# A change to a kernel

A Trainium2 kernel in Tile. Each change is traced through the code before it is run; then its result is given, and at the end why.

## The inputs

From the reference program:

~~~python
D_MODEL = 1024
BATCH = 1
SEQ = 1024
DEPTH = 2
CHUNK = 64
EPS = 1e-6
GMLP_BLOCK = 128
A_HEADS = 4
A_WIDTH = D_MODEL // 2
A_HEAD_DIM = A_WIDTH // A_HEADS
POOL_WINDOWS = (2, 4, 8, 16)
B_GROUPS = len(POOL_WINDOWS)
B_WIDTH = D_MODEL // 2
B_GROUP_DIM = B_WIDTH // B_GROUPS
AB_IN_WIDTH = 2 * A_WIDTH + B_WIDTH
AB_OUT_WIDTH = A_WIDTH + B_WIDTH
RWKV_HEAD_DIM = 64
RWKV_HEADS = D_MODEL // RWKV_HEAD_DIM
DECAY_RANK = max(32, round(1.8 * D_MODEL ** 0.5 / 32) * 32)
AAA_RANK = max(32, round(1.8 * D_MODEL ** 0.5 / 32) * 32)
MV_RANK = max(32, round(1.3 * D_MODEL ** 0.5 / 32) * 32)
GATE_RANK = max(32, round(0.6 * D_MODEL ** 0.8 / 32) * 32)
GN_EPS = 64e-5
FFN_HIDDEN = ((8 * D_MODEL // 3 + 255) // 256) * 256
N_EVEN = (DEPTH + 1) // 2
N_ODD = DEPTH // 2
kernel_name = "hybrid_gmlp_pool_rwkv7_stream_encoder"
~~~

The reference program's inputs, by name, type and shape:

~~~text
x: float32 [1, 1024, 1024]
mix_norm: float32 [2, 1024]
ffn_norm: float32 [2, 1024]
final_norm: float32 [1024]
ab_w_in: float32 [1, 1024, 1536]
ab_w_out: float32 [1, 1024, 1024]
sgu_gain: float32 [1, 512]
sgu_w_s: float32 [1, 4, 128, 128]
sgu_bias: float32 [1, 4, 128]
pool_w: float32 [1, 4, 128, 128]
pool_scale: float32 [1, 512]
rwkv_mu: float32 [1, 6, 1024]
rwkv_w_r: float32 [1, 1024, 1024]
rwkv_w_k: float32 [1, 1024, 1024]
rwkv_w_v: float32 [1, 1024, 1024]
rwkv_w_o: float32 [1, 1024, 1024]
rwkv_w0: float32 [1, 1024]
rwkv_w1: float32 [1, 1024, 64]
rwkv_w2: float32 [1, 64, 1024]
rwkv_a0: float32 [1, 1024]
rwkv_a1: float32 [1, 1024, 64]
rwkv_a2: float32 [1, 64, 1024]
rwkv_g1: float32 [1, 1024, 160]
rwkv_g2: float32 [1, 160, 1024]
rwkv_k_k: float32 [1, 1024]
rwkv_k_a: float32 [1, 1024]
rwkv_r_k: float32 [1, 16, 64]
rwkv_ln_w: float32 [1, 1024]
rwkv_ln_b: float32 [1, 1024]
rwkv_v0: float32 [0, 1024]
rwkv_v1: float32 [0, 1024, 32]
rwkv_v2: float32 [0, 32, 1024]
ffn_w_gate: float32 [2, 1024, 2816]
ffn_w_up: float32 [2, 1024, 2816]
ffn_w_down: float32 [2, 2816, 1024]
~~~

## The kernel

This version passes the check below. Parts that the changes do not touch are left out, as marked.

~~~python
import math
from contextlib import ExitStack
import concourse.bass as bass
import concourse.tile as tile
from concourse import mybir
from concourse.masks import make_identity
from concourse._compat import with_exitstack
F32 = mybir.dt.float32
F32R = mybir.dt.float32r
AF = mybir.ActivationFunctionType
ALU = mybir.AluOpType
PSUM = bass.MemoryType.PSUM
DRAM = bass.MemoryType.DRAM
P = 128
D = 1024
T = 1024
KT = D // P
HT = 512
NF = 2816 // P
EPS = 1e-6
GN_EPS = 64e-5
DEC = math.exp(-0.5)
WINS = (2, 4, 8, 16)
STOP = None
RATIO = 1.2
N0B = 1
N1A = 6
# ... lines 28 to 35 left out
):
    nc = tc.nc
    act, dve, pool, pe, sp = nc.scalar, nc.vector, nc.gpsimd, nc.tensor, nc.sync
    x = x.flatten_outer_dims()
    out = out.flatten_outer_dims()
    def open_pool(**kw):
        es = ExitStack()
        return es.enter_context(tc.tile_pool(reuse_waits="tile", **kw)), es
    def bc(ap, shape):
        return ap.to_broadcast(shape)
    const = ctx.enter_context(tc.tile_pool(name="const", bufs=1, side="left"))
    wst = ctx.enter_context(tc.tile_pool(name="wst", bufs=3, side="left"))
    dram = ctx.enter_context(tc.tile_pool(name="dram", bufs=1, space=DRAM))
    ident = const.tile([P, P], F32, name="ident")
    make_identity(nc, ident)
    ones = const.tile([P, P], F32, name="ones")
    pool.memset(ones, 1.0)
    onesd = const.tile([P, 1], F32, name="onesd")
    pool.memset(onesd, 1.0 / D)
    mhalf = const.tile([P, 16], F32, name="mhalf")
    pool.memset(mhalf, -0.5)
    C_MIX, C_FFN, C_MU, C_W0, C_A0, C_KK, C_KA, C_RK, C_LNB = 0, 16, 32, 80, 88, 96, 104, 112, 120
    vec = const.tile([P, P], F32, name="vec")
    vec2 = const.tile([P, 8], F32, name="vec2")
    omv = const.tile([P, P], F32, name="omv")
    hfv = const.tile([P, 16], F32, name="hfv")
    def col(c):
        return vec[:, c : c + 1]
    plan, raws, ready, pos = [], {}, {}, [0]
    acts, dests = set(), {}
    def push(key, parts, view=lambda t: t, dest=None):
        plan.append((key, parts, view, dest))
    def load_at(i):
        if i >= len(plan) or i in raws or (plan[i][0][0] in acts and plan[i][0][0] not in dests):
            return
        raw = wst.tile([P, D], F32, tag="raw", name="raw")
        for dst, src in plan[i][1]:
            act.dma_start(dst(raw), src)
        raws[i] = raw
    def whl():
        return wst.tile([P, D], F32R, tag="whi", name="whi"), wst.tile([P, D], F32R, tag="wlo", name="wlo")
    def split_at(i):
# ... lines 78 to 82 left out
        key, _, view, dest = plan[i]
        raw = raws[i]
# ... lines 85 to 87 left out
        hi, lo = (dest or whl)()
        split(view(raw), view(hi), view(lo))
        ready[i] = hi, lo
    def take(key):
        i = pos[0]
        assert plan[i][0] == key, (plan[i][0], key)
        pos[0] += 1
        split_at(i)
        load_at(i + 1)
        if i + 1 in raws:
            load_at(i + 2)
        if plan[i][3] != "raw":
            split_at(i + 1)
        return ready.pop(i)
    def split(src, hi, lo, eng=None):
        act.activation(hi, src, AF.Copy)
        (eng or dve).tensor_tensor(out=lo, in0=src, in1=hi.bitcast(F32), op=ALU.subtract)
    def colblk(w, m, n=P):
        return [(
            lambda raw: raw.rearrange("p (k m) -> p k m", m=P)[:, :, :n],
            w[:, m : m + n].rearrange("(k p) m -> p k m", p=P),
        )]
    def rowblk(w, r0, n=P):
        return [(lambda raw: raw[:n], w[r0 : r0 + n, :])]
    def kpair(w, kp, c0):
        return [(
            lambda raw: raw.rearrange("p (k m) -> p k m", k=2),
            w[kp * 256 : (kp + 1) * 256, c0 : c0 + 512].rearrange("(k p) m -> p k m", p=P),
        )]
    def v3(t):
        return t.rearrange("p (k m) -> p k m", m=P)
    w_in, w_out_ = ab_w_in[0], ab_w_out[0]
    ORD_Z = [11, 10, 9, 8]
    for h in range(2):
        for kp in range(4):
# ... lines 123 to 128 left out
    GROUPS = [list(range(a, min(a + 3, 18))) for a in range(0, 18, 3)] + [[18, 19], [20, 21]]
    def ffn_events(groups):
        for gi, g in enumerate(groups):
            for f in g:
                if gi == 0 or f != g[0]:
                    yield "g", f
                yield "u", f
            if gi + 1 < len(groups):
                yield "g", groups[gi + 1][0]
            yield "d", g
    def push_ffn(l, h, groups=GROUPS):
        for kind, f in ffn_events(groups):
            if kind == "g":
                push(("g", l, h, f), colblk(ffn_w_gate[l], f * P))
            elif kind == "u":
                push(("u", l, h, f), colblk(ffn_w_up[l], f * P))
            else:
                for ff in f:
                    push(("d", l, h, ff), rowblk(ffn_w_down[l], ff * P), dest=lambda: dests["d"]())
    def push_proj(h):
        push(("wa1", h), [
            (lambda raw: v3(raw)[:, :, 0:64], rwkv_w1[0].rearrange("(k p) m -> p k m", p=P)),
            (lambda raw: v3(raw)[:, :, 64:128], rwkv_a1[0].rearrange("(k p) m -> p k m", p=P)),
        ], dest="raw")
        push(("wa2", h), [(lambda raw: raw[0:64], rwkv_w2[0]), (lambda raw: raw[64:128], rwkv_a2[0])],
             dest=lambda: dests["wa2"]())
        push(("g1", h), colblk(rwkv_g1[0], 0))
        push(("g1b", h), colblk(rwkv_g1[0], 128, 32), lambda t: v3(t)[:, :, :32])
        push(("g2", h), rowblk(rwkv_g2[0], 0))
        push(("g2b", h), rowblk(rwkv_g2[0], 128, 32), lambda t: t[:32])
        for m in range(8):
            push(("k", h, m), colblk(rwkv_w_k[0], m * P))
            push(("r", h, m), colblk(rwkv_w_r[0], m * P))
        for cb in range(2):
            for kp in range(4):
                push(("v", h, cb, kp), kpair(rwkv_w_v[0], kp, cb * 512))
    def push_act(key, src):
        acts.add(key)
        for i in range(4):
            push((key, i), [(lambda raw: raw.rearrange("p (k t) -> p k t", k=2), src[:, 2 * i : 2 * i + 2, :])],
                 dest=lambda i=i: dests[key](i))
    def push_o(h):
        push_act(("y", h), y_d[h])
        for m in range(8):
            push(("o", h, m), colblk(rwkv_w_o[0], m * P))
    G0B = GROUPS[:N0B], GROUPS[N0B:]
    G1A = GROUPS[:N1A], GROUPS[N1A:]
    y_d = [dram.tile([P, KT, HT], F32, name=f"y_d{h}") for h in range(2)]
    n0_d = dram.tile([P, KT, HT], F32, name="n0_d")
    n1_d = dram.tile([P, KT, HT], F32, name="n1_d")
    push_ffn(0, 0)
    push_ffn(0, 1, G0B[0])
    push_proj(0)
    push_act("n0", n0_d)
    push_ffn(0, 1, G0B[1])
    push_o(0)
    push_proj(1)
    push_act("n1", n1_d)
    push_ffn(1, 0, G1A[0])
    push_o(1)
    push_ffn(1, 0, G1A[1])
    push_ffn(1, 1)
    nt = ctx.enter_context(tc.tile_pool(name="nt", bufs=1, side="left"))
    ha_pool, ha_es = open_pool(name="ha", bufs=1, side="left")
    hb_pool, hb_es = open_pool(name="hb", bufs=1, side="left")
    hB = hb_pool.tile([P, KT, HT], F32, name="hB")
    hA = ha_pool.tile([P, KT, HT], F32, name="hA")
    H = [hA, hB]
    h_d = {(h, i): dram.tile([P, KT, HT], F32, name=f"h_d{h}{i}") for h in range(2) for i in range(2)}
    psum = {}
    def open_psum(name, tags):
        es = ExitStack()
        pl = es.enter_context(tc.tile_pool(name=name, bufs=1, space=PSUM, reuse_waits="tile"))
        psum["pool"], psum["tags"] = pl, tags
        return es
    def pst(tag):
        t, n = psum["tags"][tag]
        return psum["pool"].tile([P, HT], F32, tag=t, bufs=n, name=t)
    def mmt():
        return pst("mm")
    def auxt():
        return pst("aux")
    DENSE = {"mm": ("mm", 5), "aux": ("aux", 3)}
    MIXED = {"mm": ("mm", 3), "aux": ("sm", 3), "sm": ("sm", 3)}
    PROJ = {"mm": ("mm", 3), "aux": ("aux", 4), "bo": ("bo", 1)}
    ps_es = open_psum("psd0", DENSE)
    def hsl(h):
        return slice(h * HT, (h + 1) * HT)
    def mm3(o, whi, wlo, xhi, xlo, first, last):
        pe.matmul(o, whi, xhi, start=first, stop=False)
        pe.matmul(o, whi, xlo, start=False, stop=False)
        pe.matmul(o, wlo, xhi, start=False, stop=last)
    def rsqrt(t):
        pool.tensor_tensor(out=t, in0=t, in1=mhalf[:, : t.shape[1]], op=ALU.pow)
    def norm_scale(h):
        acc = nt.tile([P, HT], F32, tag="nacc", bufs=1, name="nacc")
        act.activation(acc, H[h][:, 0, :], AF.Square)
        for k in range(1, KT):
            sq = nt.tile([P, HT], F32, tag="nsq", bufs=2, name="nsq")
# ... lines 228 to 232 left out
        rs = nt.tile([P, 4], F32, tag="nrs", bufs=1, name="nrs")
        dve.tensor_scalar(out=rs, in0=st[:, 0:4], scalar1=EPS, scalar2=None, op0=ALU.add)
        rsqrt(rs)
        dg = nt.tile([P, 4, P], F32, tag="nsq", bufs=2, name="ndg")
# ... lines 237 to 242 left out
    def act_tiles(pool_):
        return [pool_.tile([P, KT, HT], F32R, tag=t, name=t) for t in ("ahi", "alo")]
    def norm_split(h, c0, pool_=None, spill=None):
        b = norm_scale(h)
        if pool_ is not None:
            hi, lo = act_tiles(pool_)
        for k in range(KT):
            hn = nt.tile([P, HT], F32, tag="nsq", bufs=2, name="hn")
            dve.scalar_tensor_tensor(
                out=hn, in0=H[h][:, k, :], scalar=col(c0 + k), in1=b, op0=ALU.mult, op1=ALU.mult
            )
            if pool_ is not None:
                split(hn, hi[:, k, :], lo[:, k, :])
            if spill is not None:
                sp.dma_start(spill[:, k, :], hn)
        return (hi, lo) if pool_ is not None else None
    def stream_act(key, pool_):
        tiles = act_tiles(pool_)
        dests[key] = lambda i: [t[:, 2 * i : 2 * i + 2, :].rearrange("p k t -> p (k t)") for t in tiles]
        for i in range(4):
            take((key, i))
        return tiles
    def dense(o, whi, wlo, xhi, xlo):
        wh, wl = v3(whi), v3(wlo)
        for k in range(KT):
            mm3(o, wh[:, k, :], wl[:, k, :], xhi[:, k, :], xlo[:, k, :], k == 0, k == KT - 1)
    def residual(m, h, o):
        dve.tensor_tensor(out=H[h][:, m, :], in0=H[h][:, m, :], in1=o, op=ALU.add)
    for tt in range(8):
        xt = wst.tile([P, D], F32, tag="raw", name="xt")
# ... lines 273 to 284 left out
        if tt == 0:
            vrow = wst.tile([P, D], F32, tag="raw", name="vrow")
            vl = vrow[:, :P]
            def ld(c, src, n):
                act.dma_start(vl[c : c + n], src)
            ld(C_MIX, mix_norm.rearrange("l (k p) -> (l k) p", p=P), 16)
# ... lines 291 to 310 left out
    actp, actp_es = open_pool(name="act0", bufs=2, side="right")
    l0, l0_es = open_pool(name="l0", bufs=1, side="right")
    wsT = l0.tile([P, 4, P], F32, name="wsT")
    pw = l0.tile([P, 4, P], F32, name="pw")
    bsb = l0.tile([P, 4, P], F32, name="bsb")
    ws = wst.tile([P, D], F32, tag="raw", name="ws")
# ... lines 317 to 324 left out
    tcnt = l0.tile([P, 16], F32, name="tcnt")
# ... lines 326 to 328 left out
    hn = [norm_split(h, C_MIX, actp) for h in range(2)]
    vt = [l0.tile([P, HT], F32, tag="vz", bufs=8, name="vt") for _ in range(8)]
    vss = l0.tile([P, 8], F32, name="vss")
    for h in range(2):
        ops = [mmt() for _ in range(4)]
        for kp in range(4):
# ... lines 335 to 344 left out
        for j in range(4):
            act.activation(vt[h * 4 + j], ops[j], AF.Gelu)
            sq = nt.tile([P, HT], F32, tag="nsq", bufs=2, name="vsq")
# ... lines 348 to 354 left out
    mx = l0.tile([P, 4, T], F32, name="mx")
# ... lines 356 to 369 left out
    for m in ORD_Z:
# ... lines 371 to 373 left out
        prev = None
        for h in range(2):
            zq = l0.tile([P, HT], F32, tag="vz", bufs=8, name="zq")
# ... lines 377 to 379 left out
            zp = l0.tile([P, 16 + HT], F32, tag="zp", bufs=3, name="zp")
# ... lines 381 to 387 left out
            while w < win:
                n = l0.tile([P, 16 + HT], F32, tag="zw", bufs=2, name="zw")
# ... lines 390 to 404 left out
    for m in range(4):
        whi, wlo = take(("in", m))
        for h in range(2):
            o = mmt()
            dense(o, whi, wlo, *hn[h])
            u = l0.tile([P, HT], F32, tag="u", bufs=2, name="u")
            act.activation(u, o, AF.Gelu)
            dve.tensor_tensor(out=mx[:, m, hsl(h)], in0=mx[:, m, hsl(h)], in1=u, op=ALU.mult)
    ys = []
    for h in range(2):
        hi = actp.tile([P, KT, HT], F32R, tag="ahi", name="yhi")
        lo = actp.tile([P, KT, HT], F32R, tag="alo", name="ylo")
# ... lines 417 to 421 left out
    KORD = (4, 5, 6, 7, 0, 1, 2, 3)
    def out_block(w, xs, h, m, kord):
        wh, wl = v3(w[0]), v3(w[1])
        o = mmt()
        for i, k in enumerate(kord):
            mm3(o, wh[:, k, :], wl[:, k, :], xs[0][:, k, :], xs[1][:, k, :], i == 0, i == KT - 1)
        residual(m, h, o)
# ... lines 429 to 433 left out
    def dump(h):
        for j in range(4):
            tt = h * 4 + j
            for q in range(2):
                o = auxt()
                for jj in range(4):
                    pe.transpose(o[:, jj * P : (jj + 1) * P], H[h][:, q * 4 + jj, j * P : (j + 1) * P], ident)
                ot = wst.tile([P, D], F32, tag="raw", name="ot")
                dve.tensor_copy(ot[:, :512], o)
                sp.dma_start(out[tt * P : (tt + 1) * P, q * 512 : (q + 1) * 512], ot[:, :512])
    def fin_all():
        for e in pools[::-1]:
            e.close()
# ... lines 447 to 451 left out
    def ffn(l, h, hn, fp, groups=GROUPS):
        dests["d"] = lambda: (fp.tile([P, D], F32R, tag="wdhi", bufs=3, name="wdhi"),
                              fp.tile([P, D], F32R, tag="wdlo", bufs=3, name="wdlo"))
        sg, hid = {}, {}
        for kind, f in ffn_events(groups):
            if kind == "g":
                wg = take(("g", l, h, f))
                o = mmt()
                dense(o, *wg, *hn)
                sg[f] = fp.tile([P, HT], F32, tag="sg", bufs=2, name="sg")
                act.activation(sg[f], o, AF.Silu)
                yield
            elif kind == "u":
                wu = take(("u", l, h, f))
                o = mmt()
                dense(o, *wu, *hn)
                s = sg.pop(f)
                dve.tensor_tensor(out=s, in0=s, in1=o, op=ALU.mult)
                hi = fp.tile([P, HT], F32R, tag="hidhi", bufs=3, name="hidhi")
                lo = fp.tile([P, HT], F32R, tag="hidlo", bufs=3, name="hidlo")
                act.activation(hi, s, AF.Copy)
                dve.tensor_tensor(out=lo, in0=s, in1=hi.bitcast(F32), op=ALU.subtract)
                hid[f] = (hi, lo)
                yield
            else:
                wd = {}
                for ff in f:
                    wd[ff] = take(("d", l, h, ff))
                for m in range(KT):
                    o = mmt()
                    ms = slice(m * P, (m + 1) * P)
                    for i, ff in enumerate(f):
                        mm3(o, wd[ff][0][:, ms], wd[ff][1][:, ms], *hid[ff], i == 0, i == len(f) - 1)
                    residual(m, h, o)
                    yield
    def drive(dense_gen, side_gen=None, ratio=1.0):
        due = 0.0
        for _ in dense_gen:
            due += ratio
            while side_gen is not None and due >= 1.0:
                due -= 1.0
                if next(side_gen, "end") == "end":
                    side_gen = None
        if side_gen is not None:
            for _ in side_gen:
                pass
    NCH = T // 64
    ar_d = [dram.tile([8, P, 8, 2, 64], F32, name=f"ar_d{h}") for h in range(2)]
    bk_d = [dram.tile([8, P, 8, 2, 64], F32, name=f"bk_d{h}") for h in range(2)]
    v_d = [dram.tile([HT, D], F32, name=f"v_d{h}") for h in range(2)]
    g_d = [dram.tile([P, KT, HT], F32, name=f"g_d{h}") for h in range(2)]
    x1_d = [dram.tile([8, 2, 32, 8, 32], F32, name=f"x1_d{h}") for h in range(2)]
    xt_d = [dram.tile([8, 2, 2, 32, 8, 32], F32, name=f"xt_d{h}") for h in range(2)]
    at_d = [dram.tile([8, P, HT], F32, name=f"at_d{h}") for h in range(2)]
    pct = const.tile([P, NCH, 8], F32, name="pct")
    bon = const.tile([P, 8, 16], F32, name="bon")
    hlast = const.tile([P, KT, 1], F32, name="hlast")
    def c64(t):
        return t.rearrange("p (c t) -> p c t", t=64)
    def dense2(o, whi, wlo, xs, n=P):
        wh, wl = v3(whi), v3(wlo)
        for k in range(KT):
            mm3(o, wh[:, k, :n], wl[:, k, :n], xs[k][0], xs[k][1], k == 0, k == KT - 1)
    def sigm(dst, th):
        pool.tensor_scalar(out=dst, in0=th, scalar1=0.5, scalar2=0.5, op0=ALU.mult, op1=ALU.add)
    def project(h, last_h_pool):
        ep, ep_es = open_pool(name=f"ep{h}", bufs=1, side="right")
        np_, np_es = open_pool(name=f"np{h}", bufs=1, side="right")
        def tmp(tag, bufs=1, shape=None, dt=F32):
            return ep.tile(shape or [P, HT], dt, tag=tag, bufs=bufs, name=tag)
        hn1 = np_.tile([P, KT, 1 + HT], F32, name="hn1")
# ... lines 523 to 531 left out
        if h == 0:
            pool.tensor_copy(hlast, hn1[:, :, HT : HT + 1])
        if h == 0:
            sp.dma_start(h_d[0, 0], H[0])
        else:
            sp.dma_start(h_d[1, 1], H[1])
        last_h_pool.close()
        rp, rp_es = open_pool(name=f"rp{h}", bufs=1, side="right")
        def xpair():
            return (rp.tile([P, HT + 2], F32R, tag="xhi", bufs=16, name="xhi"),
                    rp.tile([P, HT + 2], F32R, tag="xlo", bufs=16, name="xlo"))
        w2 = tmp("w2hi", 1, [P, D], F32R), tmp("w2lo", 1, [P, D], F32R)
        w2hi, w2lo = w2
        dests["wa2"] = lambda: w2
        raw = take(("wa1", h))
# ... lines 547 to 558 left out
        for k in range(KT):
            xh, xl = xpair()
            split(hn1[:, k, :], xh[:, : 1 + HT], xl[:, : 1 + HT], pool if k % 2 else dve)
            for (wh, wl), c0 in ((wcur, 1), (wprv, 0)):
                sl = slice(c0, c0 + HT)
# ... lines 564 to 570 left out
        def mix(i):
            res = []
            for k in range(KT):
                c = C_MU + 8 * i + k
                t = tmp("mixt", 2)
                act.activation(t, hn1[:, k, 1:], AF.Identity, scale=omv[:, c : c + 1])
                dve.scalar_tensor_tensor(
                    out=t, in0=hn1[:, k, 0:HT], scalar=col(c), in1=t, op0=ALU.mult, op1=ALU.add
                )
                hi, lo = xpair()
                split(t, hi[:, :HT], lo[:, :HT], pool if k % 2 else dve)
                res.append((hi[:, :HT], lo[:, :HT]))
            return res
# ... lines 584 to 591 left out
        xs = mix(5)
# ... lines 593 to 605 left out
        for m in range(KT):
# ... lines 607 to 611 left out
            act.activation(t, o, AF.Copy)
            sp.dma_start(g_d[h][:, m, :], t)
        xk = mix(2)
        xr = mix(0)
        bo = pst("bo")
        iats, prev = {}, None
        def interact(p, ar, bk):
            oa = auxt()
            for c in range(8):
                for r in range(2):
                    pe.matmul(
                        oa[rows[r], c * 64 : (c + 1) * 64], bk[rows[r], c, 0, :], ar[rows[r], c, 0, :],
                        start=True, stop=True,
                    )
            at = tmp("kkn", 2)
            act.activation(at, oa, AF.Copy)
            if p % 4 == 0:
                iats[0] = tmp("iat", 1, [P, 32, 32])
            sp.dma_start(at_d[h][p], at)
            for r in range(2):
                for q in range(2):
                    b0 = ((p % 4 * 2 + r) * 2 + q) * 8
                    sp.dma_start(
                        iats[0][b0 : b0 + 8],
                        c64(at_d[h][p])[r * 64 + q * 32 : r * 64 + q * 32 + 32, :, q * 32 : q * 32 + 32].rearrange(
                            "s c t -> c s t"
                        ),
                    )
        def bonus(p, kt):
            for j in range(4):
                pe.matmul(
                    bo[:, j * 16 + 2 * p : j * 16 + 2 * p + 2], kt[:, j * P : (j + 1) * P], ind2, start=True, stop=True
                )
        def late(p, ar, bk, kt):
            interact(p, ar, bk)
            bonus(p, kt)
            if p % 4 == 3:
                invert(h, p - 3, iats[0], tmp)
        for p in range(KT):
            ms = slice(p * P, (p + 1) * P)
            wk = take(("k", h, p))
            o = mmt()
            dense2(o, *wk, xk)
            kt = tmp("k", 2)
            sq = tmp("kkn", 2)
            act.activation(sq, o, AF.Square, scale=col(C_KK + p))
            act.activation(kt, o, AF.Copy)
# ... lines 659 to 682 left out
            o = mmt()
            dense2(o, *wr, xr)
            rb = auxt()
            for j in range(4):
# ... lines 687 to 715 left out
        xs = mix(3)
        for cb in range(2):
            os_ = [(mmt, auxt)[(j + 2 * cb) // 2 % 2]() for j in range(4)]
            for kp in range(4):
                whi, wlo = take(("v", h, cb, kp))
                whi, wlo = (w.rearrange("p (k m) -> p k m", k=2) for w in (whi, wlo))
                for kk in range(2):
                    k = 2 * kp + kk
                    for j in range(4):
                        sl = slice(j * P, (j + 1) * P)
                        pe.matmul(os_[j], xs[k][0][:, sl], whi[:, kk], start=(k == 0), stop=False)
                        pe.matmul(os_[j], xs[k][0][:, sl], wlo[:, kk], start=False, stop=False)
                        pe.matmul(os_[j], xs[k][1][:, sl], whi[:, kk], start=False, stop=(k == KT - 1))
            for j in range(4):
                t = tmp("mixt", 2)
                act.activation(t, os_[j], AF.Copy)
                sp.dma_start(v_d[h][j * P : (j + 1) * P, cb * 512 : (cb + 1) * 512], t)
        rp_es.close()
        np_es.close()
        ep_es.close()
    def invert(h, p0, iat, tmp):
        xi = tmp("xi", 1, [P, 32, 32])
        xf = xi.rearrange("p i c -> p (i c)")
        pool.memset(xf, 0.0)
        pool.memset(xf[:, 0:1024:33], 1.0)
        for j in range(31):
            n = 31 - j
            t = tmp("it", 1, [P, 256])[:, : n * (j + 1)].rearrange("p (i c) -> p i c", c=j + 1)
            sh = [P, n, j + 1]
            dve.tensor_tensor(
                out=t, in0=bc(iat[:, j, j + 1 : 32].unsqueeze(2), sh), in1=bc(xi[:, j, 0 : j + 1].unsqueeze(1), sh),
                op=ALU.mult,
            )
            xs = xi[:, j + 1 : 32, 0 : j + 1]
            dve.tensor_tensor(out=xs, in0=xs, in1=t, op=ALU.add)
        xti = tmp("xti", 1, [P, 32, 32])
        dve.tensor_copy(xti, xi.rearrange("p i c -> p c i"))
        for pj in range(4):
            for r in range(2):
                for q in range(2):
                    b0 = ((pj * 2 + r) * 2 + q) * 8
                    if q == 0:
                        sp.dma_start(x1_d[h][:, r, :, p0 + pj, :], xi[b0 : b0 + 8])
                    sp.dma_start(xt_d[h][:, r, q, :, p0 + pj, :], xti[b0 : b0 + 8])
    rows = [slice(0, 64), slice(64, 128)]
    W = {}
    def b8(t):
        return bc(t.unsqueeze(1), [P, 8, 64])
    gm = const.tile([P, P], F32, name="gm")
# ... lines 765 to 771 left out
    state_d = const.tile([P, 8, 64], F32, name="state_d")
    pool.memset(state_d, 0.0)
    yps = {}
    def recur(h, wp):
        def wt(tag, bufs, shape):
            return wp.tile(shape, F32, tag=tag, bufs=bufs, name=tag)
        def smt():
            return pst("sm").rearrange("p (a b) -> p a b", b=64)
# ... lines 780 to 782 left out
        S = [state_d]
        def prod(lhs, rhs):
            o = smt()
            for p in range(8):
                for r in range(2):
                    pe.matmul(o[rows[r], p, :], lhs(r, p), rhs(r, p), start=True, stop=True)
            return o
        def prep(c):
# ... lines 791 to 798 left out
            XT = wt("XT", 2, [P, 8, 64])
            x1 = wt("x1", 2, [P, 8, 32])
            for r in range(2):
                for q in range(2):
                    b0 = r * 64 + q * 32
                    sp.dma_start(XT[b0 : b0 + 32, :, q * 32 : q * 32 + 32], xt_d[h][c, r, q])
                sp.dma_start(x1[r * 64 : r * 64 + 32], x1_d[h][c, r])
                pool.memset(XT[r * 64 + 32 : r * 64 + 64, :, 0:32], 0.0)
            yield
            gt = wt("gt", 2, [P, 8, 2, P])
# ... lines 809 to 861 left out
        def chain(c):
# ... lines 863 to 865 left out
            Q = wt("Q", 1, [P, 8, 64])
# ... lines 867 to 886 left out
            if c % 2 == 0:
                ypair[0] = psum["pool"].tile([P, 2, 8, 64], F32, tag="y", bufs=1, name="yp")
# ... lines 889 to 897 left out
        def post(jj):
            yp = ypair[0]
            j = h * 4 + jj
            gch = wt("gch", 1, [P, 8, P])
            sp.dma_start(gch, g_d[h][:, :, jj * P : (jj + 1) * P])
            vch = wt("vch", 1, [P, 8, 2, 64])
            sp.dma_start(vch, v_d[h][jj * P : (jj + 1) * P, :].rearrange("t (p r d) -> t p r d", r=2, d=64))
            st = wt("st", 1, [P, 2, 8, 6])
            for r in range(2):
                for p in range(8):
                    dve.bn_stats(out=st[:, r, p, :], in_=yp[:, r, p, :])
            sts = st.rearrange("p a b s -> p (a b) s")
            mean, dm, var = (wt(n, 1, [P, 16]) for n in ("mean", "dm", "var"))
            me, mo, ve, vo = (sts[:, :, i] for i in (1, 4, 2, 5))
            dve.tensor_tensor(out=mean, in0=me, in1=mo, op=ALU.add)
            dve.tensor_tensor(out=dm, in0=me, in1=mo, op=ALU.subtract)
            dve.tensor_tensor(out=var, in0=ve, in1=vo, op=ALU.add)
            dve.scalar_tensor_tensor(out=dm, in0=dm, scalar=16.0, in1=dm, op0=ALU.mult, op1=ALU.mult)
            dve.tensor_tensor(out=var, in0=var, in1=dm, op=ALU.add)
            dve.tensor_scalar(out=var, in0=var, scalar1=1.0 / 64, scalar2=GN_EPS, op0=ALU.mult, op1=ALU.add)
            rsqrt(var)
            dve.scalar_tensor_tensor(out=mean, in0=mean, scalar=-0.5, in1=var, op0=ALU.mult, op1=ALU.mult)
            yield
            ysb = wt("ysb", 1, [P, 8, 2, 64])
            for r in range(2):
                for p in range(8):
                    i = r * 8 + p
                    act.activation(
                        ysb[:, p, r, :], yp[:, r, p, :], AF.Identity, scale=var[:, i : i + 1], bias=mean[:, i : i + 1]
                    )
            yield
            yf, vf = (t.rearrange("t p r d -> t (p r d)") for t in (ysb, vch))
            pool.tensor_tensor(out=yf, in0=yf, in1=lnw, op=ALU.mult)
            v16 = vch.rearrange("t p r d -> t (p r) d")
            pool.tensor_tensor(out=v16, in0=v16, in1=bc(bon[:, j, :].unsqueeze(2), [P, 16, 64]), op=ALU.mult)
            pool.tensor_tensor(out=yf, in0=yf, in1=vf, op=ALU.add)
            yield
            for q in range(2):
                o = pst("sm").rearrange("p (a b) -> p a b", b=P)
                for i in range(4):
                    pe.transpose(o[:, i, :], yf[:, (q * 4 + i) * P : (q * 4 + i + 1) * P], ident)
                for i in range(4):
                    m = q * 4 + i
                    dve.scalar_tensor_tensor(
                        out=gch[:, m, :], in0=o[:, i, :], scalar=col(C_LNB + m), in1=gch[:, m, :],
                        op0=ALU.add, op1=ALU.mult,
                    )
                yield
            sp.dma_start(y_d[h][:, :, jj * P : (jj + 1) * P], gch)
        yield from prep(0)
        for c in range(8):
# ... lines 949 to 951 left out
            if c % 2 == 1:
                yield from post(c // 2)
    def out_proj(h, actp):
        ys = stream_act(("y", h), actp)
        yield
        for m in range(KT):
            out_block(take(("o", h, m)), ys, h, m, range(KT))
            yield
    def final(h):
        for j in range(4):
            tt = h * 4 + j
            os_ = []
            ss = nt.tile([P, 2], F32, tag="fss", bufs=2, name="fss")
            for q in range(2):
                o = auxt()
                os_.append(o)
                for jj in range(4):
                    pe.transpose(o[:, jj * P : (jj + 1) * P], H[h][:, q * 4 + jj, j * P : (j + 1) * P], ident)
                sq = nt.tile([P, HT], F32, tag="nsq", bufs=2, name="fsq")
                act.activation(sq, o, AF.Square, accum_out=ss[:, q : q + 1])
            dve.tensor_tensor(out=ss[:, 0:1], in0=ss[:, 0:1], in1=ss[:, 1:2], op=ALU.add)
            dve.tensor_scalar(
                out=ss[:, 0:1], in0=ss[:, 0:1], scalar1=1.0 / D, scalar2=EPS, op0=ALU.mult, op1=ALU.add
            )
            rsqrt(ss[:, 0:1])
            ot = wst.tile([P, D], F32, tag="raw", name="ot")
            for q in range(2):
                cs = slice(q * 512, (q + 1) * 512)
                dve.scalar_tensor_tensor(
                    out=ot[:, cs], in0=os_[q], scalar=ss[:, 0:1], in1=fgb[:, cs], op0=ALU.mult, op1=ALU.mult
                )
            sp.dma_start(out[tt * P : (tt + 1) * P, :], ot)
    def reload(pool_, h, src):
        H[h] = pool_.tile([P, KT, HT], F32, tag="h", name="h")
        sp.dma_start(H[h], src)
    a, a_es = open_pool(name="act0a", bufs=1, side="right")
    f, f_es = open_pool(name="ffn0", bufs=1, side="right")
    b, b_es = open_pool(name="act0b", bufs=1, side="left")
    hnA = norm_split(0, C_FFN, a)
    drive(ffn(0, 0, hnA, f))
    hnB = norm_split(1, C_FFN, b, n0_d)
    drive(ffn(0, 1, hnB, f, G0B[0]))
    sp.dma_start(h_d[1, 0], H[1])
    for e in (b_es, hb_es, f_es, a_es, ps_es):
        e.close()
    ps_es = open_psum("psp0", PROJ)
    project(0, ha_es)
    ps_es.close()
    ps_es = open_psum("psm0", MIXED)
    hb_pool, hb_es = open_pool(name="hb1", bufs=1, side="left")
    wp, wp_es = open_pool(name="wp0", bufs=1, side="left")
    a, a_es = open_pool(name="act1", bufs=1, side="right")
    f, f_es = open_pool(name="ffn1", bufs=1, side="right")
    hnB = stream_act("n0", a)
    reload(hb_pool, 1, h_d[1, 0])
    drive(ffn(0, 1, hnB, f, G0B[1]), recur(0, wp), RATIO)
    f_es.close()
    wp_es.close()
    ps_es.close()
    ps_es = open_psum("psd1", DENSE)
    ha_pool, ha_es = open_pool(name="ha1", bufs=1, side="right")
    reload(ha_pool, 0, h_d[0, 0])
    drive(out_proj(0, a))
    norm_split(0, C_FFN + 8, spill=n1_d)
    sp.dma_start(h_d[0, 1], H[0])
    if STOP == "mix1":
        dump(0)
    ha_es.close()
    a_es.close()
    ps_es.close()
    ps_es = open_psum("psp1", PROJ)
    project(1, hb_es)
    ps_es.close()
    ps_es = open_psum("psm1", MIXED)
    wp, wp_es = open_pool(name="wp1", bufs=1, side="left")
    a, a_es = open_pool(name="act2", bufs=1, side="right")
    f, f_es = open_pool(name="ffn2", bufs=1, side="right")
    hp, hp_es = open_pool(name="ha2", bufs=1, side="right")
    hnA = stream_act("n1", a)
    reload(hp, 0, h_d[0, 1])
    drive(ffn(1, 0, hnA, f, G1A[0]), recur(1, wp), RATIO)
    wp_es.close()
    ps_es.close()
    ps_es = open_psum("psd2", DENSE)
    b, b_es = open_pool(name="act3", bufs=1, side="left")
    hb_pool, hb_es = open_pool(name="hb2", bufs=1, side="left")
    fgb_pool, fgb_es = open_pool(name="fgb", bufs=1, side="left")
    fgb = fgb_pool.tile([P, D], F32, name="fgb")
    act.dma_start(fgb, final_norm.partition_broadcast(P))
    reload(hb_pool, 1, h_d[1, 1])
    drive(out_proj(1, b))
    if STOP == "mix1":
        dump(1)
    hnB = norm_split(1, C_FFN + 8, b)
    end = {"mix1": lambda h: None, "ffn1": dump}.get(STOP, final)
    drive(ffn(1, 0, hnA, f, G1A[1]))
# ... lines 1048 to 1050 left out
    for e in (fgb_es, hb_es, b_es, hp_es, f_es, a_es, ps_es):
        e.close()
_INS = [
# ... lines 1054 to 1058 left out
_OUTS = [((1, 1024, 1024), "float32")]
def kernel(**inputs):
# ... lines 1061 to 1067 left out
    for name in _INS:
        a = _np.ascontiguousarray(inputs[name])
        arrays[f"in_{name}_dram"] = a
        args.append(nc.dram_tensor(f"in_{name}_dram", a.shape, _mybir.dt.from_np(a.dtype), kind="ExternalInput").ap())
    for i, (shape, dtype) in enumerate(_OUTS):
        dt = _mybir.dt.from_np(_np.dtype(dtype))
        args.append(nc.dram_tensor(f"out_{i}_dram", shape, dt, kind="ExternalOutput").ap())
# ... lines 1075 to 1079 left out
~~~

## The check

Each version is built for the chip and then run in the instruction-level simulator with its race detector on. The run must end, and the outputs must be finite and agree with the reference within bounds. A version can fail by a data race, a semaphore race, a deadlock, NaN or inf, wrong values, a read of memory that it has not written, or a refusal by the build. The simulator fills memory that was never written with NaN and refuses most reads of bytes that still belong to an earlier tile. Tile gives a tile its slot at its first write; tiles of one tag take their slots in the order in which the code first writes them, while other ready work may be reordered; a deadlock over slots is found when the kernel is built.

## Change 1, to the kernel above

~~~diff
--- before.py
+++ after.py
@@ -22,9 +22,8 @@
 DEC = math.exp(-0.5)
 WINS = (2, 4, 8, 16)
 STOP = None
-RATIO = 1.2
-N0B = 1
-N1A = 6
+RATIO = 1.8
+INV = 5
 @with_exitstack
 def tile_trunk(
     ctx: ExitStack,
@@ -145,7 +144,7 @@
             else:
                 for ff in f:
                     push(("d", l, h, ff), rowblk(ffn_w_down[l], ff * P), dest=lambda: dests["d"]())
-    def push_proj(h):
+    def push_proj(h, nxt):
         push(("wa1", h), [
             (lambda raw: v3(raw)[:, :, 0:64], rwkv_w1[0].rearrange("(k p) m -> p k m", p=P)),
             (lambda raw: v3(raw)[:, :, 64:128], rwkv_a1[0].rearrange("(k p) m -> p k m", p=P)),
@@ -159,34 +158,37 @@
         for m in range(8):
             push(("k", h, m), colblk(rwkv_w_k[0], m * P))
             push(("r", h, m), colblk(rwkv_w_r[0], m * P))
+        pieces = push_act(*nxt)
         for cb in range(2):
             for kp in range(4):
                 push(("v", h, cb, kp), kpair(rwkv_w_v[0], kp, cb * 512))
+                next(pieces, None)
     def push_act(key, src):
         acts.add(key)
         for i in range(4):
-            push((key, i), [(lambda raw: raw.rearrange("p (k t) -> p k t", k=2), src[:, 2 * i : 2 * i + 2, :])],
+            yield push((key, i), [(lambda raw: raw.rearrange("p (k t) -> p k t", k=2), src[:, 2 * i : 2 * i + 2, :])],
                  dest=lambda i=i: dests[key](i))
     def push_o(h):
-        push_act(("y", h), y_d[h])
         for m in range(8):
             push(("o", h, m), colblk(rwkv_w_o[0], m * P))
-    G0B = GROUPS[:N0B], GROUPS[N0B:]
-    G1A = GROUPS[:N1A], GROUPS[N1A:]
+    G0B = [[0]], [[1, 2, 3], [4, 5, 6], [7, 8, 9], [10, 11, 12], [13, 14, 15], [16, 17, 18]], [[19], [20, 21]]
+    G1A = GROUPS[:6], GROUPS[6:7], GROUPS[7:]
     y_d = [dram.tile([P, KT, HT], F32, name=f"y_d{h}") for h in range(2)]
     n0_d = dram.tile([P, KT, HT], F32, name="n0_d")
     n1_d = dram.tile([P, KT, HT], F32, name="n1_d")
     push_ffn(0, 0)
     push_ffn(0, 1, G0B[0])
-    push_proj(0)
-    push_act("n0", n0_d)
+    push_proj(0, ("n0", n0_d))
     push_ffn(0, 1, G0B[1])
+    list(push_act(("y", 0), y_d[0]))
+    push_ffn(0, 1, G0B[2])
     push_o(0)
-    push_proj(1)
-    push_act("n1", n1_d)
+    push_proj(1, ("n1", n1_d))
     push_ffn(1, 0, G1A[0])
+    list(push_act(("y", 1), y_d[1]))
+    push_ffn(1, 0, G1A[1])
     push_o(1)
-    push_ffn(1, 0, G1A[1])
+    push_ffn(1, 0, G1A[2])
     push_ffn(1, 1)
     nt = ctx.enter_context(tc.tile_pool(name="nt", bufs=1, side="left"))
     ha_pool, ha_es = open_pool(name="ha", bufs=1, side="left")
@@ -256,9 +258,12 @@
             if spill is not None:
                 sp.dma_start(spill[:, k, :], hn)
         return (hi, lo) if pool_ is not None else None
-    def stream_act(key, pool_):
+    def open_act(key, pool_):
         tiles = act_tiles(pool_)
         dests[key] = lambda i: [t[:, 2 * i : 2 * i + 2, :].rearrange("p k t -> p (k t)") for t in tiles]
+        return tiles
+    def stream_act(key, pool_):
+        tiles = open_act(key, pool_)
         for i in range(4):
             take((key, i))
         return tiles
@@ -460,7 +465,7 @@
                 dense(o, *wg, *hn)
                 sg[f] = fp.tile([P, HT], F32, tag="sg", bufs=2, name="sg")
                 act.activation(sg[f], o, AF.Silu)
-                yield
+                yield 1.0
             elif kind == "u":
                 wu = take(("u", l, h, f))
                 o = mmt()
@@ -472,7 +477,7 @@
                 act.activation(hi, s, AF.Copy)
                 dve.tensor_tensor(out=lo, in0=s, in1=hi.bitcast(F32), op=ALU.subtract)
                 hid[f] = (hi, lo)
-                yield
+                yield 1.0
             else:
                 wd = {}
                 for ff in f:
@@ -483,11 +488,11 @@
                     for i, ff in enumerate(f):
                         mm3(o, wd[ff][0][:, ms], wd[ff][1][:, ms], *hid[ff], i == 0, i == len(f) - 1)
                     residual(m, h, o)
-                    yield
+                    yield len(f) / 8
     def drive(dense_gen, side_gen=None, ratio=1.0):
         due = 0.0
-        for _ in dense_gen:
-            due += ratio
+        for weight in dense_gen:
+            due += ratio * weight
             while side_gen is not None and due >= 1.0:
                 due -= 1.0
                 if next(side_gen, "end") == "end":
@@ -500,8 +505,8 @@
     bk_d = [dram.tile([8, P, 8, 2, 64], F32, name=f"bk_d{h}") for h in range(2)]
     v_d = [dram.tile([HT, D], F32, name=f"v_d{h}") for h in range(2)]
     g_d = [dram.tile([P, KT, HT], F32, name=f"g_d{h}") for h in range(2)]
-    x1_d = [dram.tile([8, 2, 32, 8, 32], F32, name=f"x1_d{h}") for h in range(2)]
-    xt_d = [dram.tile([8, 2, 2, 32, 8, 32], F32, name=f"xt_d{h}") for h in range(2)]
+    x1_d = [dram.tile([8, 2, 8, 32, 32], F32, name=f"x1_d{h}") for h in range(2)]
+    xt_d = [dram.tile([2, 8, 2, 8, 32, 32], F32, name=f"xt_d{h}") for h in range(2)]
     at_d = [dram.tile([8, P, HT], F32, name=f"at_d{h}") for h in range(2)]
     pct = const.tile([P, NCH, 8], F32, name="pct")
     bon = const.tile([P, 8, 16], F32, name="bon")
@@ -514,11 +519,7 @@
             mm3(o, wh[:, k, :n], wl[:, k, :n], xs[k][0], xs[k][1], k == 0, k == KT - 1)
     def sigm(dst, th):
         pool.tensor_scalar(out=dst, in0=th, scalar1=0.5, scalar2=0.5, op0=ALU.mult, op1=ALU.add)
-    def project(h, last_h_pool):
-        ep, ep_es = open_pool(name=f"ep{h}", bufs=1, side="right")
-        np_, np_es = open_pool(name=f"np{h}", bufs=1, side="right")
-        def tmp(tag, bufs=1, shape=None, dt=F32):
-            return ep.tile(shape or [P, HT], dt, tag=tag, bufs=bufs, name=tag)
+    def project_norm(h, np_):
         hn1 = np_.tile([P, KT, 1 + HT], F32, name="hn1")
         if h == 0:
             pool.memset(hn1[:, :, 0:1], 0.0)
@@ -531,15 +532,16 @@
             )
         if h == 0:
             pool.tensor_copy(hlast, hn1[:, :, HT : HT + 1])
-        if h == 0:
-            sp.dma_start(h_d[0, 0], H[0])
-        else:
-            sp.dma_start(h_d[1, 1], H[1])
-        last_h_pool.close()
-        rp, rp_es = open_pool(name=f"rp{h}", bufs=1, side="right")
-        def xpair():
-            return (rp.tile([P, HT + 2], F32R, tag="xhi", bufs=16, name="xhi"),
-                    rp.tile([P, HT + 2], F32R, tag="xlo", bufs=16, name="xlo"))
+        return hn1
+    def project(h, hn1, before_v):
+        ep, ep_es = open_pool(name=f"ep{h}", bufs=1, side="right")
+        rpA, rpA_es = open_pool(name=f"rpA{h}", bufs=1, side="right")
+        rpB, rpB_es = open_pool(name=f"rpB{h}", bufs=1, side="left")
+        rps = [rpA, rpB]
+        def tmp(tag, bufs=1, shape=None, dt=F32):
+            return ep.tile(shape or [P, HT], dt, tag=tag, bufs=bufs, name=tag)
+        def xpair(i):
+            return [rps[i].tile([P, HT + 2], F32R, tag=f"{s}{i}", bufs=8, name=s) for s in ("xhi", "xlo")]
         w2 = tmp("w2hi", 1, [P, D], F32R), tmp("w2lo", 1, [P, D], F32R)
         w2hi, w2lo = w2
         dests["wa2"] = lambda: w2
@@ -557,7 +559,7 @@
         o = mmt()
         n = 0
         for k in range(KT):
-            xh, xl = xpair()
+            xh, xl = xpair(0)
             split(hn1[:, k, :], xh[:, : 1 + HT], xl[:, : 1 + HT], pool if k % 2 else dve)
             for (wh, wl), c0 in ((wcur, 1), (wprv, 0)):
                 sl = slice(c0, c0 + HT)
@@ -568,7 +570,7 @@
         act.activation(t[0:64], o[0:64], AF.Tanh)
         act.activation(t[64:128], o[64:128], AF.Copy)
         split(t, twhi, twlo)
-        def mix(i):
+        def mix(i, ring):
             res = []
             for k in range(KT):
                 c = C_MU + 8 * i + k
@@ -577,7 +579,7 @@
                 dve.scalar_tensor_tensor(
                     out=t, in0=hn1[:, k, 0:HT], scalar=col(c), in1=t, op0=ALU.mult, op1=ALU.add
                 )
-                hi, lo = xpair()
+                hi, lo = xpair(ring)
                 split(t, hi[:, :HT], lo[:, :HT], pool if k % 2 else dve)
                 res.append((hi[:, :HT], lo[:, :HT]))
             return res
@@ -589,7 +591,7 @@
         pool.memset(ind2, 0.0)
         pool.memset(ind2[0:64, 0:1], 1.0)
         pool.memset(ind2[64:128, 1:2], 1.0)
-        xs = mix(5)
+        xs = mix(5, 1)
         sgs = []
         for nm, n, tags in (("g1", P, ("sg", "av")), ("g1b", 32, ("cum", "em"))):
             wg = take((nm, h))
@@ -611,10 +613,10 @@
             t = tmp("epx", 2)
             act.activation(t, o, AF.Copy)
             sp.dma_start(g_d[h][:, m, :], t)
-        xk = mix(2)
-        xr = mix(0)
+        xk = mix(2, 0)
+        xr = mix(0, 1)
         bo = pst("bo")
-        iats, prev = {}, None
+        prev = None
         def interact(p, ar, bk):
             oa = auxt()
             for c in range(8):
@@ -625,33 +627,42 @@
                     )
             at = tmp("kkn", 2)
             act.activation(at, oa, AF.Copy)
-            if p % 4 == 0:
-                iats[0] = tmp("iat", 1, [P, 32, 32])
             sp.dma_start(at_d[h][p], at)
-            for r in range(2):
+            if p % 4 == 3:
+                iat = tmp("iat", 1, [P, 32, 32])
                 for q in range(2):
-                    b0 = ((p % 4 * 2 + r) * 2 + q) * 8
-                    sp.dma_start(
-                        iats[0][b0 : b0 + 8],
-                        c64(at_d[h][p])[r * 64 + q * 32 : r * 64 + q * 32 + 32, :, q * 32 : q * 32 + 32].rearrange(
-                            "s c t -> c s t"
-                        ),
-                    )
+                    for j in range(4):
+                        b0 = q * 64 + j * 16
+                        for r in range(2):
+                            sp.dma_start(
+                                iat[b0 + r * 8 : b0 + r * 8 + 8],
+                                c64(at_d[h][p - 3 + j])[
+                                    r * 64 + q * 32 : r * 64 + q * 32 + 32, :, q * 32 : q * 32 + 32
+                                ].rearrange("s c t -> c s t"),
+                            )
+                return iat
         def bonus(p, kt):
             for j in range(4):
                 pe.matmul(
                     bo[:, j * 16 + 2 * p : j * 16 + 2 * p + 2], kt[:, j * P : (j + 1) * P], ind2, start=True, stop=True
                 )
+        inv = []
         def late(p, ar, bk, kt):
-            interact(p, ar, bk)
+            iat = interact(p, ar, bk)
             bonus(p, kt)
-            if p % 4 == 3:
-                invert(h, p - 3, iats[0], tmp)
+            if iat is not None:
+                inv.append(invert(h, p - 3, iat, tmp))
+        def invert_on(n):
+            while inv and n:
+                n -= 1
+                if next(inv[0], "end") == "end":
+                    inv.pop(0)
         for p in range(KT):
             ms = slice(p * P, (p + 1) * P)
             wk = take(("k", h, p))
             o = mmt()
             dense2(o, *wk, xk)
+            invert_on(INV)
             kt = tmp("k", 2)
             sq = tmp("kkn", 2)
             act.activation(sq, o, AF.Square, scale=col(C_KK + p))
@@ -682,6 +693,7 @@
             wr = take(("r", h, p))
             o = mmt()
             dense2(o, *wr, xr)
+            invert_on(INV)
             rb = auxt()
             for j in range(4):
                 for r in range(2):
@@ -713,11 +725,15 @@
             prev = (p, ar, bk, kt)
         late(*prev)
         dve.tensor_copy(bon[:, h * 4 : h * 4 + 4, :], bo[:, 0:64].rearrange("p (a b) -> p a b", b=16))
-        xs = mix(3)
+        rpB_es.close()
+        xs = mix(3, 0)
+        before_v()
         for cb in range(2):
             os_ = [(mmt, auxt)[(j + 2 * cb) // 2 % 2]() for j in range(4)]
             for kp in range(4):
                 whi, wlo = take(("v", h, cb, kp))
+                if cb == 0:
+                    take((f"n{h}", kp))
                 whi, wlo = (w.rearrange("p (k m) -> p k m", k=2) for w in (whi, wlo))
                 for kk in range(2):
                     k = 2 * kp + kk
@@ -726,12 +742,13 @@
                         pe.matmul(os_[j], xs[k][0][:, sl], whi[:, kk], start=(k == 0), stop=False)
                         pe.matmul(os_[j], xs[k][0][:, sl], wlo[:, kk], start=False, stop=False)
                         pe.matmul(os_[j], xs[k][1][:, sl], whi[:, kk], start=False, stop=(k == KT - 1))
+                invert_on(INV)
             for j in range(4):
                 t = tmp("mixt", 2)
                 act.activation(t, os_[j], AF.Copy)
                 sp.dma_start(v_d[h][j * P : (j + 1) * P, cb * 512 : (cb + 1) * 512], t)
-        rp_es.close()
-        np_es.close()
+        invert_on(99)
+        rpA_es.close()
         ep_es.close()
     def invert(h, p0, iat, tmp):
         xi = tmp("xi", 1, [P, 32, 32])
@@ -748,15 +765,15 @@
             )
             xs = xi[:, j + 1 : 32, 0 : j + 1]
             dve.tensor_tensor(out=xs, in0=xs, in1=t, op=ALU.add)
+            yield
+        sp.dma_start(x1_d[h][p0 : p0 + 4].rearrange("p r c i j -> (p r c) (i j)"), xf[0:64])
         xti = tmp("xti", 1, [P, 32, 32])
         dve.tensor_copy(xti, xi.rearrange("p i c -> p c i"))
-        for pj in range(4):
-            for r in range(2):
-                for q in range(2):
-                    b0 = ((pj * 2 + r) * 2 + q) * 8
-                    if q == 0:
-                        sp.dma_start(x1_d[h][:, r, :, p0 + pj, :], xi[b0 : b0 + 8])
-                    sp.dma_start(xt_d[h][:, r, q, :, p0 + pj, :], xti[b0 : b0 + 8])
+        for q in range(2):
+            sp.dma_start(
+                xt_d[h][q, p0 : p0 + 4].rearrange("p r c i j -> (p r c) (i j)"),
+                xti[q * 64 : q * 64 + 64].rearrange("p c i -> p (c i)"),
+            )
     rows = [slice(0, 64), slice(64, 128)]
     W = {}
     def b8(t):
@@ -801,8 +818,10 @@
             for r in range(2):
                 for q in range(2):
                     b0 = r * 64 + q * 32
-                    sp.dma_start(XT[b0 : b0 + 32, :, q * 32 : q * 32 + 32], xt_d[h][c, r, q])
-                sp.dma_start(x1[r * 64 : r * 64 + 32], x1_d[h][c, r])
+                    sp.dma_start(
+                        XT[b0 : b0 + 32, :, q * 32 : q * 32 + 32], xt_d[h][q, :, r, c].rearrange("p i j -> i p j")
+                    )
+                sp.dma_start(x1[r * 64 : r * 64 + 32], x1_d[h][:, r, c].rearrange("p i j -> i p j"))
                 pool.memset(XT[r * 64 + 32 : r * 64 + 64, :, 0:32], 0.0)
             yield
             gt = wt("gt", 2, [P, 8, 2, P])
@@ -951,12 +970,9 @@
                 yield from prep(c + 1)
             if c % 2 == 1:
                 yield from post(c // 2)
-    def out_proj(h, actp):
-        ys = stream_act(("y", h), actp)
-        yield
+    def out_proj(h, ys):
         for m in range(KT):
             out_block(take(("o", h, m)), ys, h, m, range(KT))
-            yield
     def final(h):
         for j in range(4):
             tt = h * 4 + j
@@ -984,51 +1000,64 @@
     def reload(pool_, h, src):
         H[h] = pool_.tile([P, KT, HT], F32, tag="h", name="h")
         sp.dma_start(H[h], src)
+    np_, np_es = open_pool(name="np0", bufs=1, side="right")
     a, a_es = open_pool(name="act0a", bufs=1, side="right")
     f, f_es = open_pool(name="ffn0", bufs=1, side="right")
     b, b_es = open_pool(name="act0b", bufs=1, side="left")
     hnA = norm_split(0, C_FFN, a)
     drive(ffn(0, 0, hnA, f))
     hnB = norm_split(1, C_FFN, b, n0_d)
+    hn1 = project_norm(0, np_)
+    sp.dma_start(h_d[0, 0], H[0])
     drive(ffn(0, 1, hnB, f, G0B[0]))
     sp.dma_start(h_d[1, 0], H[1])
-    for e in (b_es, hb_es, f_es, a_es, ps_es):
+    for e in (b_es, hb_es, ha_es, f_es, a_es, ps_es):
         e.close()
+    def early(key, name):
+        def go():
+            a, nxt["a_es"] = open_pool(name=name, bufs=1, side="left")
+            nxt["hn"] = open_act(key, a)
+        return go
+    nxt = {}
     ps_es = open_psum("psp0", PROJ)
-    project(0, ha_es)
+    project(0, hn1, early("n0", "act1"))
+    np_es.close()
     ps_es.close()
     ps_es = open_psum("psm0", MIXED)
     hb_pool, hb_es = open_pool(name="hb1", bufs=1, side="left")
     wp, wp_es = open_pool(name="wp0", bufs=1, side="left")
-    a, a_es = open_pool(name="act1", bufs=1, side="right")
     f, f_es = open_pool(name="ffn1", bufs=1, side="right")
-    hnB = stream_act("n0", a)
     reload(hb_pool, 1, h_d[1, 0])
-    drive(ffn(0, 1, hnB, f, G0B[1]), recur(0, wp), RATIO)
+    drive(ffn(0, 1, nxt["hn"], f, G0B[1]), recur(0, wp), RATIO)
+    wp_es.close()
+    y, y_es = open_pool(name="y0", bufs=1, side="left")
+    ys = stream_act(("y", 0), y)
+    drive(ffn(0, 1, nxt["hn"], f, G0B[2]))
     f_es.close()
-    wp_es.close()
     ps_es.close()
+    np_, np_es = open_pool(name="np1", bufs=1, side="right")
     ps_es = open_psum("psd1", DENSE)
     ha_pool, ha_es = open_pool(name="ha1", bufs=1, side="right")
     reload(ha_pool, 0, h_d[0, 0])
-    drive(out_proj(0, a))
+    hn1 = project_norm(1, np_)
+    sp.dma_start(h_d[1, 1], H[1])
+    out_proj(0, ys)
     norm_split(0, C_FFN + 8, spill=n1_d)
     sp.dma_start(h_d[0, 1], H[0])
     if STOP == "mix1":
         dump(0)
-    ha_es.close()
-    a_es.close()
-    ps_es.close()
+    for e in (ha_es, y_es, hb_es, nxt["a_es"], ps_es):
+        e.close()
     ps_es = open_psum("psp1", PROJ)
-    project(1, hb_es)
+    project(1, hn1, early("n1", "act2"))
+    np_es.close()
     ps_es.close()
     ps_es = open_psum("psm1", MIXED)
+    hp, hp_es = open_pool(name="ha2", bufs=1, side="left")
     wp, wp_es = open_pool(name="wp1", bufs=1, side="left")
-    a, a_es = open_pool(name="act2", bufs=1, side="right")
     f, f_es = open_pool(name="ffn2", bufs=1, side="right")
-    hp, hp_es = open_pool(name="ha2", bufs=1, side="right")
-    hnA = stream_act("n1", a)
     reload(hp, 0, h_d[0, 1])
+    hnA = nxt["hn"]
     drive(ffn(1, 0, hnA, f, G1A[0]), recur(1, wp), RATIO)
     wp_es.close()
     ps_es.close()
@@ -1039,16 +1068,18 @@
     fgb = fgb_pool.tile([P, D], F32, name="fgb")
     act.dma_start(fgb, final_norm.partition_broadcast(P))
     reload(hb_pool, 1, h_d[1, 1])
-    drive(out_proj(1, b))
+    ys = stream_act(("y", 1), b)
+    drive(ffn(1, 0, hnA, f, G1A[1]))
+    out_proj(1, ys)
     if STOP == "mix1":
         dump(1)
     hnB = norm_split(1, C_FFN + 8, b)
     end = {"mix1": lambda h: None, "ffn1": dump}.get(STOP, final)
-    drive(ffn(1, 0, hnA, f, G1A[1]))
+    drive(ffn(1, 0, hnA, f, G1A[2]))
     end(0)
     drive(ffn(1, 1, hnB, f))
     end(1)
-    for e in (fgb_es, hb_es, b_es, hp_es, f_es, a_es, ps_es):
+    for e in (fgb_es, hb_es, b_es, hp_es, nxt["a_es"], f_es, ps_es):
         e.close()
 _INS = [
     "x", "mix_norm", "ffn_norm", "final_norm", "ab_w_in", "ab_w_out", "sgu_gain", "sgu_w_s", "sgu_bias",
~~~

### Trace

1. The diff, hunk by hunk.
 - RATIO becomes 1.8, INV = 5 is new, and N0B and N1A go.
 - `push_proj(h, nxt)` interleaves the four act pieces with the first four v loads. `push_act` becomes a generator. G0B and G1A become three parts each, with the y pieces between parts.
 - `stream_act` is split into `open_act` and the takes.
 - `ffn` yields weights and `drive` uses them.
 - `x1_d` is [8,2,8,32,32] and `xt_d` is [2,8,2,8,32,32].
 - `project_norm` is separated out. The x ring becomes rpA (right) and rpB (left), eight slots per tag.
 - `interact` fetches iat once per four p. `invert` becomes a generator stepped by `invert_on`. The v loop takes `n{h}` pieces.
 - The prep reads follow the new layouts, `out_proj` is a plain function, and the pool opens and closes are reordered.

2. Plan against takes. For h=0 the pushes are v00, n0/0, v01, n0/1, v02, n0/2, v03, n0/3, v10..v13. `next(pieces, None)` returns None afterwards. The project loop takes `("v", h, cb, kp)` and then, when cb == 0, `(f"n{h}", kp)`, which is the same order. `acts.add(key)` runs at the first `next`, during planning, so `acts` is complete before any take.

3. Is an n piece fetched before it has a destination? At take ("r",0,7), `load_at(i+2)` reaches n0/0. Key "n0" is in acts but not in dests, so it returns. `before_v()` then sets dests["n0"] ahead of take v00, which loads n0/0 and splits it into act1. The inside of `split_at` is partly left out. Its printed tail reads `raws[i]`, and the former v13 to n0/0 boundary also had no raw at that point.

4. Other plan boundaries. G0B covers 0; 1..18; 19; 20,21, all 22 blocks. G1A covers 0..17; 18,19; 20,21. Both push and take use `ffn_events` on the same lists, and every list opens with a "g". Order for h=0: G0B[1], y0, G0B[2], o, proj(1). The main code runs drive, `stream_act`, drive, `out_proj`, project. For h=1: G1A[0], y1, G1A[1], o, G1A[2], matched likewise. Groups have at most 3 members, so three hid and wd slots suffice.

5. Generators. `list(push_act(...))` exhausts the y pushes. `out_proj` has no yield left and is called directly, so its body runs. Every `drive` receives an `ffn` generator yielding numbers: 1.0, or 3/8 in a d step. The side generator is drained at the end whatever the ratio.

6. iat layout. The partition is q*64 + j*16 + r*8 + c. For p=3 the sources are at_d[0..3], for p=7 they are at_d[4..7], all written by an earlier `sp.dma_start(at_d[h][p], at)`. These are DRAM tiles whose dependence is tracked, so the order does not rest on the queue. All 128 partitions are filled: 2*4*2 pieces of 8.

7. x1. `xf[0:64]` is q=0 with row pj*16+r*8+c. The destination "(p r c)" has p weight 16, r weight 8, c weight 1, which is equal. Columns are (i j) on both sides. The read `x1_d[h][:, r, c]` is [8,32,32], turned to i p j = [32,8,32], the shape of `x1[r*64 : r*64+32]` and the same values as before.

8. xt. `xti[q*64 : q*64+64]` goes to `xt_d[h][q, p0:p0+4]`, with the same row map. The read `[q, :, r, c]` gives p i j, turned to i p j, for XT's [32,8,32] block. Both p0=0 and p0=4 are written, so each p in 0..7 has bytes before recur reads.

9. Stepping of invert. One run needs 32 nexts: 31 yields, then the end. The first run is appended by late(3), in iteration 4, at a call site left out. Iterations 5, 6 and 7 give 30 nexts, plus 0 or 5 from iteration 4. In the worst case j=30 still has to read old iat when late(7) writes new iat, bufs=1. Does that make a cycle? Step j=30 needs only old iat and old xi. Neither depends on new iat, so it can be scheduled while the new DMA awaits the slot. The second run starts only after `inv.pop(0)`, so xi, it and xti follow order. The v loop adds 40 nexts, and `invert_on(99)` comes before `ep_es.close()`, so both runs are emitted in full.

10. x rings. Ring 0 holds the wa1 inputs, mix(2) and mix(3). Ring 1 holds mix(5) and mix(0). Each use takes eight pairs. xk (ring 0) and xr (ring 1) live together through the p loop on separate slots. mix(5)'s reader is the g1 stage, before mix(0). mix(3) reuses xk's slots after the last k matmul. rpB closes after all r matmuls, and act1's reuse of its bytes falls under `reuse_waits="tile"`.

11. Weight ring. The v loop holds v kp while take n kp splits v kp+1: two live whi tiles of three slots. The n pieces use their own destination. PSUM PROJ is 3+4+1 banks, unchanged.

12. Pool order. Left, first half: ha, hb, act0b; closed b, hb, ha. rpB0 opens and closes, then act1, hb1, wp0; wp0 closes, y0 opens; closed y, hb, act1. Right: np0, act0a, ffn0; f and a close; ep0, rpA0 open, closed rpA, ep, np. Then ffn1, closed; np1, ha1; ha closed; ep1, rpA1, closed rpA, ep, np. Second half, left: act2, ha2, wp1 closed, act3, hb2, fgb; closed fgb, hb, b, hp, act2. Every close is last-in-first-out per side.

13. Space. The growth is np0 (8*513*4 = 16,416 B) beside ffn0. Printed const about 5,856; wst 36,864; nt about 6,240; two H tiles 32,768; act0a and act0b 65,536; ffn0 24,576+4,096+12,288 = 40,960. The sum is about 204,640 B against about 208 KiB (the Trainium skill's SBUF page: 224 KiB less 16 KiB of scratch). About 8 KiB remains for unprinted tiles in const and `norm_scale`. Even a [P, D] row there (4,096 B) fits. The end phase moves pools between sides with little change in its sum.

14. State of H. H[0] is final after ffn(0,0), so `project_norm(0)` and h_d[0,0] carry the right values, and ha closes after them. H[1] after block 0 goes to h_d[1,0] and is reloaded before blocks 1..21. `project_norm(1)` follows G0B[2], so it sees all 22 blocks. hlast is written in `project_norm(0)`, long before h=1. DENSE has both mm and aux for the norm.

15. n sources. n0_d is spilled by `norm_split(1, C_FFN, b, n0_d)` before project(0), and n1_d before project(1). `stream_act(("y", h), ...)` comes after the drive that drains recur, so y_d is fully written.

16. Weighing. No step ended in a fault. The riskiest new access is the reuse of rpB's bytes by act1 in the middle of project. It is closed by `rpB_es.close()` after `late(*prev)` and by `before_v()` ahead of the first v take. Next is the unprinted part of the space sum, with about 8 KiB to spare. The forecast is that the check passes.

Verdict before the run: it passes the check (chance of passing: 82 in 100).

### Result

The version passed the check.

## Why change 1 passed

A near version produced NaN or inf:

~~~text
NonfiniteError: at_d0_1897 has 8192 nan elements, 100%
~~~

From that version to this one:

~~~diff
--- before.py
+++ after.py
@@ -628,4 +628,5 @@
             at = tmp("kkn", 2)
             act.activation(at, oa, AF.Copy)
+            sp.dma_start(at_d[h][p], at)
             if p % 4 == 3:
                 iat = tmp("iat", 1, [P, 32, 32])
~~~

The reshaped fetch in `interact` could most easily have broken. At p=3 and p=7 one `iat` is filled from four DRAM planes, `c64(at_d[h][p - 3 + j])` with j = 0..3, so three of the planes were produced by earlier calls. The line that keeps this right is `sp.dma_start(at_d[h][p], at)`, which stays outside `if p % 4 == 3:`. It runs for each of the eight p, ahead of that call's reads, and is the only printed line that writes `at_d`.

The near version lacks that line. `at` is still computed from PSUM, but nothing reaches `at_d`, and the simulator fills unwritten memory with NaN. The message agrees: `at_d0_1897` is likely the h=0 tile, and 8192 elements is exactly one piece, 32 (s) x 8 (c) x 32 (t). At 100% NaN the whole piece was unwritten. The first such read is at p=3.

The deciding rule comes from the code and the check: each DRAM byte read must have a writer. Order between the write and the reads, both issued from `sp`, does not rest on the queue. The Trainium skill's DMA page says two DMAs are not ordered without a completion wait; Tile generates that wait from the tracked dependence. No chip run of the near version is shown.

The trace in hindsight. The forecast was right. Step 6 decided it: it named `sp.dma_start(at_d[h][p], at)` as the writer, gave at_d[0..3] and at_d[4..7] as sources, and counted 16 pieces of 8 partitions.

Step 5 is false in "1.0, or 3/8 in a d step": `yield len(f) / 8` also gives 1/8 for [0] and [19], and 2/8 for [18, 19] and [20, 21]. It changes only pacing.

Steps 3 and 9 leaned on left-out lines, the body of `split_at` and the place where `late` is called. Step 13 left about 8 KiB for unprinted tiles, and its claim about the end phase was not summed. The pass settles in the build and simulator that the pools fit, that the single `iat` slot makes no deadlock, and that the act boundary loads properly.

To carry over. When per-iteration DRAM fetches are gathered into one later batch, check that the store feeding them still runs in every iteration, outside the batch's condition, and covers each plane the batch reads.
